# A change to a kernel

A Trainium2 kernel in raw Bass. Each change is traced through the code before it is run; then its result is given, and at the end why.

## The inputs

From the reference program:

~~~python
D_MODEL = 1024
BATCH = 1
SEQ = 256
DEPTH = 1
HEAD_DIM = 64
N_BRANCHES = 4
BRANCH_WIDTH = D_MODEL // 4
A_HEADS = BRANCH_WIDTH // HEAD_DIM
A_PATTERNS = ((128, 1), (512, 4), (2048, 16))
A_BLOCK = 128
B_HEADS = BRANCH_WIDTH // HEAD_DIM
B_LATENT = D_MODEL // 16
IDX_HEADS = 8
IDX_DIM = 32
TOPK_MAX = 256
TOPK_DIV = 4
Q_BLOCK = 128
C_HEADS = 4
C_KEY_DIM = 32
C_VAL_DIM = BRANCH_WIDTH // C_HEADS
C_GATE_RANK = 16
C_GATE_TAU = 16.0
C_CHUNK = 64
D_HEADS = 4
D_HEAD_SIZE = BRANCH_WIDTH // D_HEADS
D_DECAY_RANK = 16
D_ICLR_RANK = 16
D_GATE_RANK = 32
D_GN_EPS = 64e-5
D_IN_WIDTH = 3 * BRANCH_WIDTH + D_DECAY_RANK + D_ICLR_RANK + D_GATE_RANK
RPB_BUCKETS = 32
RPB_MAX_DIST = 2048
RPB_HEADS = A_HEADS + B_HEADS
MOE_GROUPS = 4
MOE_PER_GROUP = 8
MOE_EXPERTS = MOE_GROUPS * MOE_PER_GROUP
MOE_TOPK = 2
MOE_HIDDEN = 256
DN_ALPHA = (2 * DEPTH) ** 0.25
DN_BETA = (8 * DEPTH) ** -0.25
LN_EPS = 1e-5
IN_WIDTH = sum(w for _, w in IN_SPLITS)
DEPTH_2 = 2
GRID_W = 64
def setup_inputs(seed=0):
    out = dict(first_inputs(seed))
    for name, value in second_inputs(seed + 1).items():
        if name != "x":
            out[name + "_2"] = value
    return out
def setup_inputs(seed=0):
    import zlib
    import numpy as np
    out = dict(_drawn_inputs(seed))
    spreads = {}
    factors = {'b_kv_gain': 5.534,
     'c_a_up': 2.863,
     'c_norm_gain': 4.887,
     'd_w2': 4.626,
     'd_a0': 6.289,
     'd_k_k': 8.0,
     'd_k_a': 4.491,
     'd_gn_w': 6.473,
     'd_gn_b': 8.0,
     'ln_b': 3.063,
     'router_g_bias': 8.0,
     'router_e_bias': 7.97,
     'ctx_2': 5.646,
     'l0_q_gain_2': 8.0,
     'l0_k_gain_2': 8.0,
     'l0_rpb_2': 8.0,
     'l0_ln1_b_2': 2.796,
     'l0_conv_b_2': 8.0,
     'l0_ln2_b_2': 2.796,
     'l1_cq_gain_2': 8.0,
     'l1_ckv_gain_2': 8.0,
     'l1_w_uq_2': 5.625,
     'l1_ln1_b_2': 2.926,
     'l1_conv_b_2': 36.273,
     'l1_ln2_b_2': 2.868}
    for name, (base, spread) in spreads.items():
        noise = np.random.default_rng([zlib.crc32(name.encode()), seed]).standard_normal(out[name].shape)
        drawn = base * np.exp(spread * noise) if base else spread * noise
        out[name] = __import__('jax').numpy.asarray(drawn.astype(out[name].dtype))
    for name, factor in factors.items():
        out[name] = (out[name] * factor).astype(out[name].dtype)
    return out
~~~

## The kernel

This version passes the check below. Parts that the changes do not touch are left out, as marked.

~~~python
import math
from contextlib import ExitStack
import numpy as np
import concourse.bass as bass
from concourse import mybir
F32 = mybir.dt.float32
F32R = mybir.dt.float32r
ALU = mybir.AluOpType
ACT = mybir.ActivationFunctionType
AX = mybir.AxisListType
P = 128
D = 1024
KC = D // P
S = 256
NBANK = 8
RING = 6
SPLIT_RING = 3
BLOCKS = 8
TILE = BLOCKS * P
NP = 3
# ... lines 21 to 29 left out
ADA = 6 * D
# ... lines 31 to 45 left out
def stream_plan():
    order = [("in", 26), ("ada0", ADA // 128), ("ada1", ADA // 128), ("merge", 40), ("out", 8)]
# ... lines 48 to 50 left out
              ("l1downB", HF)]
    first, at = {}, 0
    for name, n in order:
        first[name] = at
# ... lines 55 to 60 stand in the diff
    for e in range(EXPERTS):
        tiles += [("gate", e), ("up", e)]
        if e:
            tiles.append(("down", e - 1))
    return tiles + [("down", EXPERTS - 1)]
def columns(items):
    at, out = 0, {}
    for name, n in items:
        out[name] = (at, n)
        at += n
    return out, at
# ... lines 72 to 86 left out
def build(nc, wall, consts, params, xin, ctxin, rpb_pad, out, upto=99):
    first, n_tiles, stage_tiles = stream_plan()
    split_order = [first[st] + n for st in SPLIT for n in range(stage_tiles[st])]
    split_at = {t: i for i, t in enumerate(split_order)}
    whole_at = {t: i for i, t in enumerate(t for t in range(n_tiles) if t not in split_at)}
    moe0 = first["moe"]
    split0 = split_at[moe0]
    def run_end(t):
        while t < n_tiles and (t in split_at) == ((t - 1) in split_at or t == 0):
            t += 1
        return t
    with ExitStack() as ctx:
        def sb(name, shape, dtype=F32):
            return ctx.enter_context(nc.sbuf_tensor(name, shape, dtype))
# ... lines 101 to 108 left out
        w_hi = sb("w_hi", [P, SPLIT_RING, TILE], F32R)
        w_lo = sb("w_lo", [P, SPLIT_RING, TILE], F32R)
# ... lines 111 to 126 left out
        ps = [ctx.enter_context(nc.psum_tensor(f"bank{b}", [P, 512], F32))[:, :] for b in range(NBANK)]
# ... lines 128 to 133 left out
        class Arena:
            def __init__(self, region, size, start=0, region_f32r=None):
                self.region, self.size, self.at, self.region_f32r = region, size, start, region_f32r
            def take_f32r(self, *shape):
                return self.take(*shape, region=self.region_f32r)
            def take(self, *shape, region=None):
                n = int(np.prod(shape))
                a = (self.region if region is None else region)[:, self.at:self.at + n]
                self.at += n
                assert self.at <= self.size, (self.at, self.size)
# ... lines 144 to 167 left out
        a1_common = a1.at
        dF = a1.take(7, S + 1)
        dF_end = a1.at
        bA = Arena(BIG, 12288)
        bias1 = bA.take(8, 2, S)
        att1_L = bA.take(3, S)
        att1_P = bA.take(NP, S)
        att1_PT = bA.take(NP, 2, P)
# ... lines 176 to 195 left out
        dU = Arena(BIG, 12288, bD.at)
# ... lines 197 to 207 left out
        assert max(aA.at, cU.at) <= arena_n - 2 * P
# ... lines 209 to 258 left out
        cq_hi, cq_lo = [ARR[:, a3.at + o:a3.at + o + 6 * S].rearrange("p (k t) -> p k t", k=6) for o in (0, 6 * S)]
# ... lines 260 to 268 left out
        scr_ada = nc.dram_tensor("ada_results", [2, 4, ADA], F32, kind="Internal").ap()
        scr_gate = nc.dram_tensor("gate_rows", [EXPERTS, S], F32, kind="Internal").ap()
        bank_ready = [sem(f"bank_ready{b}") for b in range(NBANK)]
        bank_free = [sem(f"bank_free{b}") for b in range(NBANK)]
# ... lines 273 to 279 left out
        att1, att2, att3 = [], [], []
        for br, (fq, fk, fv) in enumerate(((F["aq"], F["ak"], av), (F["bq"], None, vb))):
            for h in range(4):
                r = slice(64 * (h % 2), 64 * (h % 2) + 64)
                for i in range(2):
                    k = fk[r, h // 2, :] if br == 0 else F["ckv"][r, 0, :]
                    att1.append(spec(fq[r, h // 2, i * P:(i + 1) * P], k,
                                     [fv[:, t, h * 64:(h + 1) * 64] for t in range(2)],
                                     ysT[r, br, h // 2, i * P:(i + 1) * P], bias=bias1[:, 4 * br + h, i, :]))
        for h in range(16):
            r = slice(64 * (h % 2), 64 * (h % 2) + 64)
            for i in range(4):
# ... lines 292 to 298 left out
                if i < 2:
                    b = na_bias[:, h - 8, i, :] if h >= 8 else None
                    att2.append(spec(q[:, i * P:(i + 1) * P], kk, [V0[:, t, v0:v0 + 64] for t in range(4)], y, b, 512))
                else:
                    att2.append(spec(q[:, i * P:(i + 1) * P], kk[:, S:2 * S],
                                     [V0[:, t, v0:v0 + 64] for t in (2, 3)], y, None, S))
        for h in range(16):
            for i in range(2):
                att3.append(spec(q1[0:96, h, i * P:(i + 1) * P], kT1[0:96, h % 2, :],
# ... lines 308 to 310 left out
        def att_order(st, n):
            for i in range(n + NP):
                if st == "att3" and i % 2 == 0 and i < n:
                    yield ("kT", i // 2)
                if i < n:
                    yield (st, "S", i)
                if 0 <= i - NP + 1 < n:
# ... lines 318 to 323 stand in the diff
            return KC * "abcdef".index(which)
        FAM1 = ["N", "A", "GRB", "GAK", "GRK", "Vt", "Bt", "Kt"]
        FAM2 = ["D2", "D2t", "Z1", "W1", "D4", "D4t", "Z2", "W2", "D8", "D8t", "Z3", "W3", "Pm", "Pt", "P2t", "Y1", "T"]
        plan = []
        def add(*names):
            plan.extend(names)
        add(*[("in", b) for b in range(11)], "ckvms")
        add(*[("in", b) for b in range(11, 16)], "vb")
# ... lines 332 to 342 stand in the diff
            for what in ("X", "U", "Yc", "M"):
                if what == "M" and c == NCH - 1:
                    continue
                add((what, c, 0), (what, c, 1))
# ... lines 347 to 351 left out
        add(("rt", 0), ("rt", 1), "BANK4", "gateT")
        plan.append("MOE")
        add(("mean", "b"), ("var", "b"))
        L0_ORDER = [("l0in", m) for m in range(7)] + [("qms", m) for m in range(5)] \
# ... lines 356 to 362 stand in the diff
                add(("l0g", j), ("l0v", j))
            add(*[("l0down", half, m) for m in range(KC)])
        add(("mean", "d"), ("var", "d"))
# ... lines 366 to 372 stand in the diff
                add(("l1g", j), ("l1v", j))
            add(*[("l1down", half, m) for m in range(KC)])
# ... lines 375 to 380 stand in the diff
                continue
# ... lines 382 to 388 stand in the diff
        def bank(eng, name):
            b, use = job[name]
            eng.wait_ge(bank_ready[b], use)
            return ps[b]
        def evacuated(eng, name):
            b, use = job[name]
            eng.wait_ge(bank_free[b], use)
        def frees(ins, name):
            ins.then_inc(bank_free[job[name][0]], 1)
# ... lines 398 to 401 left out
        def _(sp):
# ... lines 403 to 407 left out
            while t < n_tiles:
                old = t - RING
                place = split_at if old in split_at else whole_at
                freed = w_split if old in split_at else w_free
# ... lines 412 to 420 left out
                while t < end:
# ... lines 422 to 429 left out
        def _(gp_):
# ... lines 431 to 440 left out
            for l in range(2):
                for g in range(ADA // 512):
                    evacuated(gp_, ("ada", l, g // 2, g % 2))
# ... lines 444 to 447 left out
                for part, mat in enumerate((ada_mat, ada_mat_lo)):
# ... lines 449 to 464 left out
                        gp_.dma_start(dst, src).then_inc(sem("na_bias"), 16)
        @block.tensor
        def _(pe):
# ... lines 468 to 474 stand in the diff
                if use > 1:
                    pe.wait_ge(bank_free[b], use - 1)
                return ps[b]
# ... lines 478 to 480 left out
            def note(ins, done):
                if done is not None:
                    ins.then_inc(bank_ready[job[done][0]], 1)
                elif state["pending"] is not None:
                    ins.then_inc(*state["pending"])
                    state["pending"] = None
            def release():
                if state["held"]:
                    free = w_used if state["tile"] in split_at else w_free
                    more = 0
                    if state["pending"] is not None:
                        assert state["pending"][0] is free
                        more = state["pending"][1]
                    state["pending"] = (free, state["held"] + more)
                    state["held"] = 0
            def tile(stage, n):
                t = first[stage] + n
                if t != state["tile"]:
                    if state["tile"] is not None:
                        assert t == state["tile"] + 1, (stage, n, state)
                        release()
                    if t in split_at:
                        pe.wait_ge(w_split, split_at[t] + 1)
                    else:
                        pe.wait_ge(w_ready[t % RING], 16 * (t // RING + 1))
                    state["tile"], state["held"] = t, 1
                if t in split_at:
                    return w_hi[:, split_at[t] % SPLIT_RING, :], w_lo[:, split_at[t] % SPLIT_RING, :]
                return ring[:, t % RING, :]
            def hold(stage, n0, n):
                ws = [tile(stage, n0)]
                for q in range(1, n):
                    t = first[stage] + n0 + q
# ... lines 514 to 516 left out
                state["tile"], state["held"] = first[stage] + n0 + n - 1, n
                return ws
            def held_last():
                pe.wait_ge(w_ready[state["tile"] % RING], 16 * (state["tile"] // RING + 1))
            def split_sum(o, a, b_, start, stop, done=None, **kw):
                for n, (l, r) in enumerate(((a[0], b_[1]), (a[1], b_[0]), (a[0], b_[0]))):
                    ins = nc.tensor.matmul(o, l, r, start=start and n == 0, stop=stop and n == 2, **kw)
                    if n == 2 and done is not None:
# ... lines 525 to 530 left out
            def split_linear(name, stage, n0, nk, x, o, each=None):
                for k in range(nk):
                    if each is not None:
                        pe.wait_ge(each[0], each[1] + k + 1)
                    w = tile(stage, (n0 + k) // BLOCKS)
                    split_product(o, w, (n0 + k) % BLOCKS, x[0][:, k, :],
                                  x[1][k] if isinstance(x[1], list) else x[1][:, k, :], k == 0, k == nk - 1,
                                  bank_ready[job[name][0]] if k == nk - 1 else None)
            def wblk(stage, n):
                return tile(stage, n // BLOCKS)[:, (n % BLOCKS) * P:(n % BLOCKS + 1) * P]
            def linear(name, stage, n0, nk, x, o=None, done=True):
                b = open_(name) if o is None else o
                for k in range(nk):
                    mm(b, wblk(stage, n0 + k), x(k), k == 0, k == nk - 1, name if done and k == nk - 1 else None)
# ... lines 545 to 552 stand in the diff
                        for k in range(2):
                            mm(b[0:64, :], ukv[2 + k][:, h * 64:h * 64 + 64],
                               ckv1[:, k, :], k == 0, k == 1, item if k == 1 else None)
                        if h == 15:
                            release()
                        continue
                    _, what, i = item
                    s = specs[i]
                    b = open_(item)
                    nk = s["nk"]
                    if what == "S":
                        before(i)
                        mm(b[:, 0:nk], s["q"], s["k"], done=item)
                    elif what == "T":
                        pe.wait_ge(sem("att_probs"), before_[st] + i + 1)
                        Pb = att1_P if st == "att1" else att2_P
                        for t in range(nk // P):
                            transpose(b[:, t * P:(t + 1) * P], Pb[:, i % NP, t * P:(t + 1) * P], ident,
                                      item if t == nk // P - 1 else None)
                    else:
                        evacuated(pe, (st, "T", i))
                        PT = att1_PT if st == "att1" else att2_PT
                        r0 = 64 * (s["o"].start_partition() // 64)
                        for t in range(nk // P):
                            mm(b[r0:r0 + 64, 0:P], s["v"][t], PT[:, i % NP, t, :], t == 0, t == nk // P - 1,
                               item if t == nk // P - 1 else None)
# ... lines 579 to 587 left out
            for n, name in enumerate(IN_BLOCKS):
# ... lines 589 to 600 left out
                if name == "iw":
                    b = open_(("in", n))
                    w = tile("in", n)
                    for t in range(2):
                        ts = slice(t * P, (t + 1) * P)
                        for k in range(KC):
                            cs = slice(k * P, k * P + 8)
                            split_sum(b[:, t * 8:(t + 1) * 8], (x_hi[:, k, ts], x_lo[k][:, ts]), (w[0][:, cs], w[1][:, cs]),
                                      k == 0, k == KC - 1,
                                      bank_ready[job[("in", n)][0]] if t == 1 and k == KC - 1 else None)
                elif name in ("cv0", "av0"):
                    bs = [open_(("in", n + t)) for t in range(2)]
                    for k in range(KC):
                        w = tile("in", n + k // 4)
                        cs = slice((k % 4) * S, (k % 4 + 1) * S)
                        for t in range(2):
                            ts = slice(t * P, (t + 1) * P)
                            split_sum(bs[t][:, 0:S], (x_hi[:, k, ts], x_lo[k][:, ts]), (w[0][:, cs], w[1][:, cs]),
                                      k == 0, k == KC - 1, bank_ready[job[("in", n + t)][0]] if k == KC - 1 else None)
# ... lines 620 to 624 left out
            for i in range(2):
                for q in range(4):
                    b = open_(("ix", i, q))
                    r = slice(32 * q, 32 * q + 32)
                    for m in range(2):
# ... lines 630 to 645 stand in the diff
                for m in range(2):
                    mm(b[:, m * S:(m + 1) * S], p_("lora")[r0:r0 + k, m * P:(m + 1) * P], small_act[r0:r0 + k, :],
                       done=name if m else None)
            b = open_("ca")
            mm(b[:, 0:S], p_("lora")[R_C:R_C + 16, 0:P], small_act[R_C:R_C + 16, :], done="ca",
               tile_position=(96, 0))
# ... lines 652 to 658 stand in the diff
            pe.wait_ge(sem("c_feat"), 1)
            for t in range(2):
                transpose(b[:, t * P:(t + 1) * P], C["kd"][:, t * P:(t + 1) * P], ident, "ckd" if t else None)
# ... lines 662 to 695 left out
            b = open_("kkn")
            pe.wait_ge(sem("d_kk_sq"), 1)
            mm(b, c_("blockones"), DD["t"].rearrange("p a b -> p (a b)"), done="kkn")
# ... lines 699 to 736 left out
            for c in range(NCH):
                def per_pair(what, terms):
                    for p in range(2):
                        b = open_((what, c, p))
                        r = slice(64 * p, 64 * p + 64)
                        for m in range(2):
                            ts = terms(r, m)
                            for n, (l, r_) in enumerate(ts):
# ... lines 745 to 772 left out
            for m in range(KC):
                for half in range(2):
                    b = open_(("gt", m, half))
                    for n in (2 * half, 2 * half + 1):
                        w = tile("merge", m * 5 + n)
                        for k in range(KC):
                            split_product(b[:, (n % 2) * S:(n % 2 + 1) * S], w, k, x_hi[:, k, :], x_lo[k], k == 0,
                                          k == KC - 1,
                                          bank_ready[job[("gt", m, half)][0]] if n % 2 and k == KC - 1 else None)
                for half in range(2):
                    b = open_(("br", m, half))
                    w = tile("merge", m * 5 + 4)
                    for n in (2 * half, 2 * half + 1):
                        if m == 0:
                            pe.wait_ge(sem("ys_split"), n + 1)
                        for k in range(2):
                            split_product(b[:, (n % 2) * S:(n % 2 + 1) * S], w, n * 2 + k, ys_hi[:, n, k, :],
                                          ys_lo[:, n, k, :], k == 0, k == 1,
                                          bank_ready[job[("br", m, half)][0]] if n % 2 and k == 1 else None)
# ... lines 792 to 805 left out
            def split_tile(n, r=None, last=False):
                i = split0 + n
                pe.wait_ge(w_split, i + 1 if r is None else r * 12 + (i + 1))
                state["pending"] = (w_used, 1)
                return w_hi[:, i % SPLIT_RING, :], w_lo[:, i % SPLIT_RING, :]
            def hidden(e_par, base, r=None):
                for part in range(2):
                    b = ps[2 * e_par + part]
                    for m in range(2):
                        n = base + 2 * part + m
                        w = split_tile(n, r)
                        if n == 0:
                            state["pending"] = None
# ... lines 819 to 822 left out
            def down(e_par, base, r=None, last=False):
                for k in range(2):
                    w = split_tile(base + k, r)
                    for m in range(KC):
                        split_product(ps[4 + m // 2][:, (m % 2) * S:(m % 2 + 1) * S], w, m, mh_hi[:, e_par, k, :],
                                      mh_lo[:, e_par, k, :], False, last and k == 1 and m % 2 == 1,
                                      sem("moe_down") if k == 1 and m == KC - 1 else None, skip_group_check=True)
            assert job["gateT"][0] >= 4 and len({job[("rt", t)][0] for t in range(2)} & {0, 1}) == 0
            for bb in range(2):
                pe.wait_ge(bank_free[bb], moe_uses[bb])
# ... lines 833 to 837 left out
            for bb in range(2, NBANK):
                pe.wait_ge(bank_free[bb], moe_uses[bb])
            for bb in range(4):
                mm(ps[4 + bb][:, :], c_("zeros"), con[:, 0:512], True, False, skip_group_check=True)
# ... lines 842 to 852 left out
            state["tile"], state["held"] = first["moe"] + stage_tiles["moe"] - 1, 1
# ... lines 854 to 858 left out
            for kind, n in L0_ORDER:
                if kind == "l0vals":
                    continue
# ... lines 862 to 869 left out
                elif n == 5:
                    b = open_(("l0in", n))
                    w = tile("l0in", n)
                    for t in range(4):
                        ts = slice(t * P, (t + 1) * P)
                        for k in range(KC):
                            cs = slice(k * P, (k + 1) * P)
                            last = t == 3 and k == KC - 1
                            split_sum(b[:, ts], (x[0][:, k, ts], x[1][:, k, ts]), (w[0][:, cs], w[1][:, cs]),
                                      k == 0, k == KC - 1, bank_ready[job[("l0in", n)][0]] if last else None)
# ... lines 880 to 882 left out
            bs = [open_(("l0vals", t)) for t in range(4)]
            for k in range(KC):
                w = tile("l0in", 14 + k // 2)
                cs = slice((k % 2) * 512, (k % 2 + 1) * 512)
                for t in range(4):
                    ts = slice(t * P, (t + 1) * P)
                    split_sum(bs[t], (x[0][:, k, ts], x[1][:, k, ts]), (w[0][:, cs], w[1][:, cs]), k == 0,
                              k == KC - 1, bank_ready[job[("l0vals", t)][0]] if k == KC - 1 else None)
# ... lines 891 to 896 left out
            attention("att2", att2, lambda i: None)
# ... lines 898 to 901 left out
            def ffn(l, n):
                x = in_split(n)
                u = [u_hi[:, :, 0:n], u_lo[:, :, 0:n]]
                for half, part in enumerate("AB"):
                    chunks = range(UP_A) if half == 0 else range(UP_A, FF)
                    for j in chunks:
                        for q, nm in enumerate((f"l{l}g", f"l{l}v")):
# ... lines 909 to 935 left out
            for m in range(8):
                b = open_(("uq", m))
                for q in range(2):
                    for k in range(6):
# ... lines 940 to 942 left out
                        split_product(b[:, q * S:(q + 1) * S], tile("l1uq", n // BLOCKS), n % BLOCKS, cq_hi[:, k, :],
                                      cq_lo[:, k, :], k == 0, k == 5,
                                      bank_ready[job[("uq", m)][0]] if q and k == 5 else None)
# ... lines 946 to 951 left out
            ukv = hold("l1ukv", 0, 4)
            for hf in range(2):
                for t in range(4):
                    b = open_(("v1", t, hf))
                    for k in range(2):
                        mm(b, ckv1[:, k, t * P:(t + 1) * P],
                           ukv[k][:, hf * 512:(hf + 1) * 512], k == 0, k == 1,
# ... lines 959 to 967 left out
            attention("att3", att3, before3, ukv)
# ... lines 969 to 976 left out
        def _(act):
            seq = [0]
            chain = sem("act_seq")
            def step(ins, name=None):
                if name is None:
# ... lines 982 to 993 left out
            fed = [0]
            def feed(stage, n):
                t = first[stage] + n
                upto_ = split_at[min(t + SPLIT_RING, run_end(t + 1 if t >= 0 else 1)) - 1] + 1
                for i in range(fed[0], upto_):
                    t = split_order[i]
                    act.wait_ge(w_ready[t % RING], 16 * (t // RING + 1))
                    if i >= SPLIT_RING:
# ... lines 1002 to 1010 stand in the diff
                        act.wait_ge(sem("att_negmax"), before_[st] + i + 1)
                        if i >= NP:
                            b, use = job[(st, "T", i - NP)]
                            act.wait_ge(bank_ready[b], use)
                        den = SV[:, 8 + i % 4:9 + i % 4]
                        nm = SV[:, i % 4:i % 4 + 1]
                        if s["bias"] is not None:
                            tell(f(Pb[:, i % NP, 0:nk], L[:, i % 3, 0:nk], ACT.Exp, bias=nm, accum_out=den), "att_exp")
                        else:
                            ins = f(Pb[:, i % NP, 0:nk], bank(act, (st, "S", i))[:, 0:nk], ACT.Exp, bias=nm,
                                    accum_out=den)
                            frees(ins, (st, "S", i))
                    j = i - NP + 1
                    if 0 <= j < n:
                        nk = specs[j]["nk"]
                        if j >= NP:
                            b, use = job[(st, "O", j - NP)]
                            act.wait_ge(bank_ready[b], use)
                        b = bank(act, (st, "T", j))
                        frees(f(PT[:, j % NP, 0:nk // P, :], b[:, 0:nk].rearrange("p (a b) -> p a b", b=P), ACT.Copy),
                              (st, "T", j))
            def layer_norm(which, n, gname, bname, dst, then=None):
# ... lines 1033 to 1038 left out
                for k in range(KC):
# ... lines 1040 to 1042 left out
                    if then is not None and k >= 2:
                        then(k - 2)
                if then is not None:
                    then(KC - 2)
                    then(KC - 1)
            def h_high(n, which):
                z, _ = ln_bufs(n)
# ... lines 1050 to 1056 left out
            for m in range(2):
                for nm in ("iq", "bq", "cg", "aq", "ak"):
                    dst[f"{nm}{m}"] = F[nm][:, m, :]
                for q, nm in enumerate(("dr", "dk", "dv")):
# ... lines 1061 to 1070 left out
            for n, name in enumerate(IN_BLOCKS):
# ... lines 1072 to 1105 left out
            def ada_rows_out(t):
                for q in range(2):
                    name = ("ada", t // (ADA // 1024), t % (ADA // 1024), q)
                    n = 2 * t + q
# ... lines 1110 to 1121 stand in the diff
                    ins = f(DZ[name[1]][:, m, :], b[:, m * S:(m + 1) * S], ACT.Sigmoid,
                            bias=p_("d_w0" if name == "dw" else "d_a0")[:, m:m + 1])
                    if m:
# ... lines 1125 to 1131 stand in the diff
            step(f(C["ab"], C["zb"], ACT.Abs))
            step(f(C["ab"], C["ab"], ACT.Exp, scale=-1.0))
            tell(f(C["ln"], C["ab"], ACT.Ln, bias=1.0), "c_softplus")
            act.wait_ge(sem("c_cum"), 1)
# ... lines 1136 to 1157 left out
            tell(f(DD["e1"], bank(act, "kkn").rearrange("p (a b) -> p a b", a=2), ACT.Sqrt), "d_kk_norm")
            frees(f(DD["e2"][:, 0, 0:1], DD["cum"][:, 0, 0:1], ACT.Copy), "kkn") if False else None
# ... lines 1160 to 1169 left out
            for fam in FAM2:
                if fam[0] in "ZW" or fam in ("Y1", "T"):
                    continue
# ... lines 1173 to 1211 left out
            def highs(c, n, r=None):
                for i in range(c, c + n):
                    need = 16 * ((moe0 + i) // RING + 1)
                    act.wait_ge(w_ready[(moe0 + i) % RING], need if r is None else r * (16 * 12 // RING) + need)
                    q = split0 + i
                    if q >= SPLIT_RING:
                        act.wait_ge(w_used, q - SPLIT_RING + 1 if r is None else r * 12 + (q - SPLIT_RING + 1))
                    f(w_hi[:, q % SPLIT_RING, :], ring[:, (moe0 + i) % RING, :], ACT.Copy).then_inc(w_high, 1)
# ... lines 1220 to 1232 left out
            def silu(par_, n):
                act.wait_ge(sem("moe_gate"), n + 1)
                f(m_sg[:, par_, :, :], ps[2 * par_].rearrange("p (a b) -> p a b", a=2), ACT.Silu)\
# ... lines 1236 to 1258 left out
            fed[0] = split0 + 6 * EXPERTS
# ... lines 1260 to 1265 left out
            for n in range(18):
# ... lines 1267 to 1270 left out
                if n >= 14:
                    feed("l0in", 17)
                    frees(f(V0[:, n - 14, P:], bank(act, ("l0vals", n - 14))[:, :], ACT.Copy), ("l0vals", n - 14))
                    continue
# ... lines 1275 to 1289 left out
            attention("att2", att2, att2_P, att2_PT, att2_L)
            def y_high(st, per, y, hi):
                for k in range(KC):
                    evacuated(act, (st, "O", per * (k + 1) - 1))
                    tell(f(hi[:, k, :], y[:, k, :], ACT.Copy), "y_high")
            def gated(name, l, n, stage=None):
                for m in range(KC):
                    if stage is not None:
# ... lines 1298 to 1303 left out
                    if m >= 2 or stage is not None and stage[-1] == "B":
                        act.wait_ge(sem("z_written"), z_n - 1)
                    g = 16 if stage is None else 40
# ... lines 1307 to 1312 left out
            y_high("att2", 8, yT0, y0_hi)
# ... lines 1314 to 1316 left out
            def ffn(l, n):
# ... lines 1318 to 1322 left out
                for half, part in enumerate("AB"):
                    chunks = range(UP_A) if half == 0 else range(UP_A, FF)
                    for j in chunks:
# ... lines 1326 to 1333 left out
                        while done <= j - 2:
# ... lines 1335 to 1340 left out
                    while done < (half + 1) * HF:
# ... lines 1342 to 1376 left out
            attention("att3", att3, att2_P, att2_PT, None)
            y_high("att3", 4, yT1, y1_hi)
# ... lines 1379 to 1384 left out
        def _(dve):
# ... lines 1386 to 1389 left out
            fed = [0]
            def low(i, t, r_need):
                dve.wait_ge(w_high, r_need)
                V.tensor_tensor(w_lo[:, i % SPLIT_RING, :], ring[:, t % RING, :],
                                w_hi[:, i % SPLIT_RING, :].bitcast(F32), ALU.subtract).then_inc(w_split, 1)
            def feed(stage, n):
                t = first[stage] + n
                upto_ = split_at[min(t + SPLIT_RING, run_end(t + 1 if t >= 0 else 1)) - 1] + 1
                for i in range(fed[0], upto_):
                    low(i, split_order[i], i + 1)
                fed[0] = max(fed[0], upto_)
            def rest(o, x, high):
                return V.tensor_tensor(o, x, high.bitcast(F32), ALU.subtract)
            def step(ins, name=None):
                if name is None:
# ... lines 1405 to 1408 left out
                    counts[name] = counts.get(name, 0) + 1
                    ins.then_inc(sem(name), 1)
                    dve.wait_ge(sem(name), counts[name])
# ... lines 1412 to 1420 stand in the diff
                        if h >= 2:
                            dve.wait_ge(bank_ready[job[(st, "S", i - 3)][0]], job[(st, "S", i - 3)][1])
                        frees(V.tensor_copy(kT1[0:64, h % 2, :], b[0:64, :]), ("kT", h))
                    if i < n:
                        s = specs[i]
                        nk = s["nk"]
                        b = bank(dve, (st, "S", i))
                        nm = SV[:, i % 4:i % 4 + 1]
                        if s["bias"] is not None:
                            if i >= 3 and counts_exp(specs, i - 3):
                                dve.wait_ge(sem("att_exp"), exp_before[st] + counts_exp(specs, i - 3))
                            nb = s["bias"].shape[1]
                            ins = V.tensor_tensor(L[:, i % 3, 0:nb], b[:, 0:nb], s["bias"], ALU.add)
                            if nk > nb:
                                ins = V.tensor_copy(L[:, i % 3, nb:nk], b[:, nb:nk])
                            frees(ins, (st, "S", i))
                            evacuated(dve, (st, "S", i))
                            tell(V.tensor_reduce(nm, L[:, i % 3, 0:nk], AX.X, ALU.max, negate=True), "att_negmax")
                        else:
                            tell(V.tensor_reduce(nm, b[:, 0:nk], AX.X, ALU.max, negate=True), "att_negmax")
                    j = i - 1
                    if 0 <= j < n:
                        s = specs[j]
                        if s["bias"] is not None:
                            dve.wait_ge(sem("att_exp"), exp_before[st] + counts_exp(specs, j))
                        else:
                            evacuated(dve, (st, "S", j))
                        rd = SV[:, 12 + j % 4:13 + j % 4]
                        tell(V.reciprocal(rd, SV[:, 8 + j % 4:9 + j % 4]), "att_recip")
                    j = i - NP - 1
                    if 0 <= j < n:
                        o = specs[j]["o"]
                        r0 = 64 * (o.start_partition() // 64)
                        frees(V.tensor_copy(o, bank(dve, (st, "O", j))[r0:r0 + 64, 0:P]), (st, "O", j))
                    j = i - 1
                    if 0 <= j < n:
                        s = specs[j]
                        dve.wait_ge(sem("att_recip"), counts["att_recip"])
                        tell(V.tensor_scalar(Pb[:, j % NP, 0:s["nk"]], Pb[:, j % NP, 0:s["nk"]], rd, None, ALU.mult),
                             "att_probs")
            def counts_exp(specs, i):
                return sum(s["bias"] is not None for s in specs[:i + 1])
            def layer_norm(which, n, eps, then=None):
# ... lines 1464 to 1477 left out
                for k in range(KC):
                    tell(V.tensor_tensor(z[:, k, :], z[:, k, :], lnst[:, 2, 0:n], ALU.mult), "scaled")
                    if then is not None and k:
                        then(k - 1)
                if then is not None:
# ... lines 1483 to 1537 left out
            for k in range(KEEP // 8):
                for i in range(2):
                    tell(V.max(top8[:, i, :], work[:, i, k % 2, :]), "top8")
                feed("ada0", 2 * k - 1)
# ... lines 1542 to 1545 left out
                feed("ada0", 2 * k)
                dve.wait_ge(sem("replaced"), 2 * k + 2)
            for i in range(2):
                step(V.tensor_scalar(selm[:, i, :], work[:, i, 0, :], -2e38, NEG, ALU.is_gt, ALU.mult))
            feed("ada0", 2 * (KEEP // 8))
# ... lines 1551 to 1558 stand in the diff
            step(V.tensor_scalar(C["zb"], c_z, p_("c_a_bias"), None, ALU.add), "c_zb")
            dve.wait_ge(sem("c_softplus"), 1)
            step(V.scalar_tensor_tensor(C["la"], C["zb"], 0.0, C["ln"], ALU.min, ALU.subtract))
            step(V.tensor_scalar(C["la"], C["la"], 1.0 / 16, None, ALU.mult))
# ... lines 1563 to 1600 left out
            evacuated(dve, "dw")
            evacuated(dve, "da")
            evacuated(dve, "dg")
# ... lines 1604 to 1621 left out
            frees(V.tensor_tensor(DD["kk"], DD["kk"], DD["e1"], ALU.mult), "kkn")
            evacuated(dve, "kkn")
# ... lines 1624 to 1648 left out
            for fam in FAM2:
                add_to = "Z" if fam[0] == "Z" else "W" if fam[0] == "W" else {"Y1": "Z", "T": "Y1"}.get(fam)
                for p in range(2):
                    r = slice(64 * p, 64 * p + 64)
                    if add_to is None and p == 1:
                        continue
                    b = bank(dve, (fam, p))[r, :].rearrange("p (a b) -> p a b", a=8)
                    if add_to is None:
# ... lines 1657 to 1708 left out
            for i in (12, 13, 14, 15, 8, 9, 10, 11, 0, 1, 2, 3, 4, 5, 6, 7):
                evacuated(dve, ("att1", "O", i))
# ... lines 1711 to 1714 left out
            for l in range(2):
# ... lines 1716 to 1721 left out
                for q, g in enumerate((8, 32)):
                    step(V.tensor_scalar(SC1[:, l, q, :, :], MOD[:, l, g:g + 8, :], 1.0, None, ALU.add), "mods")
            z, _ = ln_bufs(S)
# ... lines 1725 to 1766 left out
            def lows(c, n, r=None):
                for i in range(c, c + n):
                    q = split0 + i
                    low(q, moe0 + i, q + 1 if r is None else r * 12 + (q + 1))
# ... lines 1771 to 1806 left out
            def raw_hidden(par_, n):
                dve.wait_ge(sem("moe_gated"), n + 1)
                dve.wait_ge(sem("moe_up"), n + 1)
                V.tensor_tensor(m_t[:, par_, :, :], m_t[:, par_, :, :],
                                ps[2 * par_ + 1].rearrange("p (a b) -> p a b", a=2), ALU.mult)\
# ... lines 1812 to 1840 left out
            fed[0] = split0 + 6 * EXPERTS
            dve.wait_ge(sem("moe_down"), EXPERTS)
            for m in range(KC):
                step(V.scalar_tensor_tensor(z[:, m, :], X1[:, m, :], ALPHA1, ps[4 + m // 2][:, (m % 2) * S:(m % 2 + 1) * S],
# ... lines 1845 to 1848 left out
            def modulate(l, q, n, which):
                before = KC * (2 * l + q)
                hi, lo = in_split(n)
                zz, _ = ln_bufs(n)
                def chunk(k):
# ... lines 1854 to 1860 left out
                    if k:
                        dve.wait_ge(sem("h_high"), before + k)
# ... lines 1863 to 1897 left out
            def y_low(y, hi, lo, before):
                for k in range(KC):
                    dve.wait_ge(sem("y_high"), before + k + 1)
                    tell(rest(lo[:, k, :], y[:, k, :], hi[:, k, :]), "y_split")
            def residual(name, n, stage=None):
                zz, _ = ln_bufs(n)
# ... lines 1904 to 2075 left out
def lay_out(v):
# ... lines 2077 to 2136 left out
    ukv = v["l1_w_ukv_2"].reshape(2, P, 16, 2, 64)
# ... lines 2138 to 2205 left out
~~~

## The check

Each version is built for the chip and then run in the instruction-level simulator with its race detector on. The run must end, and the outputs must be finite and agree with the reference within bounds. A version can fail by a data race, a semaphore race, a deadlock, NaN or inf, wrong values, a read of memory that it has not written, or a refusal by the build. The simulator fills memory that was never written with NaN and refuses most reads of bytes that still belong to an earlier tile.

## Change 1, to the kernel above

~~~diff
--- before.py
+++ after.py
@@ -55,6 +55,9 @@
         at += n
     return first, at, dict(order)
 SPLIT = ("in", "ada0", "ada1", "merge", "out", "moe", "l0in", "l0out", "l0upA", "l0downA", "l0upB", "l0downB", "l1in", "l1uq", "l1out", "l1upA", "l1downA", "l1upB", "l1downB")
+ADA_GROUPS = 2 * ADA // 1024
+ADA_FIRST = 7
+ADA_STEP = 2
 UP_A = HF + 1
 def moe_tiles():
     tiles = []
@@ -318,6 +321,7 @@
                     yield (st, "T", i - NP + 1)
                 if 0 <= i - NP < n:
                     yield (st, "O", i - NP)
+                yield "STEP"
         before_ = {"att1": 0, "att2": len(att1), "att3": len(att1) + len(att2)}
         exp_before = {"att1": 0, "att2": len(att1), "att3": len(att1) + 16}
         def nth(which):
@@ -332,11 +336,12 @@
         add(*[("in", b) for b in range(16, 26)])
         add("t5")
         add(*[("ix", i, b) for i in range(2) for b in range(4)])
-        add(*[("ada", l, g, q) for l in range(2) for g in range(ADA // 1024) for q in range(2)])
-        add("dw", "da", "dg", "ca")
-        add(*att_order("att1", 16))
+        ada_jobs = [("ada", l, g, q) for l in range(2) for g in range(ADA // 1024) for q in range(2)]
+        add(*ada_jobs[:2 * ADA_FIRST])
+        add("dw", "da", "dg", "ca", "SIX_BANKS")
+        add(*[item for item in att_order("att1", 16) if item != "STEP"])
         add("ckd", *[("catt", h) for h in range(4)], *[("cupd", c) for c in range(3)], *[("co", hp, q) for hp in range(2) for q in range(2)], "coms")
-        add("kkn")
+        add("EIGHT_BANKS", "kkn")
         for fam in FAM1 + FAM2:
             add((fam, 0), (fam, 1))
         for c in range(NCH):
@@ -356,7 +361,7 @@
             + [("l0in", m) for m in range(7, 13)] + [("rope0", m) for m in range(5)] \
             + [("l0in", 13)] + [("l0vals", t) for t in range(4)]
         add(*L0_ORDER)
-        add(*att_order("att2", 64))
+        add(*[item for item in att_order("att2", 64) if item != "STEP"])
         add(*[("l0out", m) for m in range(KC)], ("mean", "c"), ("var", "c"))
         for half, chunks in enumerate((range(UP_A), range(UP_A, FF))):
             for j in chunks:
@@ -366,7 +371,7 @@
         add(*[("l1in", m) for m in range(9)], "cqms", "ckvms1")
         add("krope", *[("uq", m) for m in range(8)], *[("qrope", m) for m in range(8)])
         add(*[("v1", t, hf) for hf in range(2) for t in range(4)])
-        add(*att_order("att3", 32))
+        add(*[item for item in att_order("att3", 32) if item != "STEP"])
         add(*[("l1out", m) for m in range(KC)], ("mean", "e"), ("var", "e"))
         for half, chunks in enumerate((range(UP_A), range(UP_A, FF))):
             for j in chunks:
@@ -375,6 +380,7 @@
         add(("mean", "f"), ("var", "f"))
         job, at, uses = {}, 0, [0] * NBANK
         moe_uses = None
+        banks = NBANK
         for name in plan:
             if name == "MOE":
                 moe_uses = list(uses)
@@ -382,7 +388,17 @@
             if name == "BANK4":
                 at += -(at - 4) % NBANK
                 continue
-            b = at % NBANK
+            if name == "SIX_BANKS":
+                banks = NBANK - 2
+                for n, ada_job in enumerate(ada_jobs[2 * ADA_FIRST:]):
+                    b = banks + n % 2
+                    uses[b] += 1
+                    job[ada_job] = (b, uses[b])
+                continue
+            if name == "EIGHT_BANKS":
+                banks = NBANK
+                continue
+            b = at % banks
             uses[b] += 1
             job[name] = (b, uses[b])
             at += 1
@@ -468,7 +484,7 @@
             state = {"tile": None, "held": 1, "pending": None, "at": 0}
             def open_(name):
                 b, use = job[name]
-                while plan[state["at"]] in ("MOE", "BANK4"):
+                while plan[state["at"]] in ("MOE", "BANK4", "SIX_BANKS", "EIGHT_BANKS"):
                     state["at"] += 1
                 assert plan[state["at"]] == name, (plan[state["at"]], name)
                 state["at"] += 1
@@ -545,8 +561,12 @@
             def transpose(o, i, ident, done=None):
                 note(nc.tensor.transpose(o, i, ident), done)
             ident = c_("ident")
-            def attention(st, specs, before, ukv=None):
+            def attention(st, specs, before, ukv=None, between=None):
                 for item in att_order(st, len(specs)):
+                    if item == "STEP":
+                        if between is not None:
+                            between()
+                        continue
                     if item[0] == "kT":
                         h = item[1]
                         b = open_(item)
@@ -630,16 +650,28 @@
                         mm(b[:, m * S:(m + 1) * S], F["iq"][r, m, i * P:(i + 1) * P], F["ik"][r, 0, :],
                            done=("ix", i, q) if m else None)
             pe.wait_ge(sem("cond_split"), 1)
-            for l in range(2):
-                for g in range(ADA // 1024):
-                    bs = [open_(("ada", l, g, q)) for q in range(2)]
+            def ada_products():
+                for t in range(ADA_GROUPS):
+                    names = [("ada", t // (ADA // 1024), t % (ADA // 1024), q) for q in range(2)]
+                    if t < ADA_FIRST:
+                        bs = [open_(name) for name in names]
+                    else:
+                        bs = [ps[job[name][0]] for name in names]
+                        for name in names:
+                            pe.wait_ge(bank_free[job[name][0]], job[name][1] - 1)
                     for k in range(KC):
-                        w = tile(f"ada{l}", g * KC + k)
+                        w = tile("ada0", t * KC + k)
                         for q in range(2):
                             cs = slice(q * 512, (q + 1) * 512)
                             mm(bs[q], cond_st[:, k, :], w[1][:, cs], k == 0, False)
                             mm(bs[q], cond_st[:, k, :], w[0][:, cs], False, k == KC - 1,
-                               ("ada", l, g, q) if k == KC - 1 else None)
+                               names[q] if k == KC - 1 else None)
+                        yield
+            ada_tiles = ada_products()
+            def ada(n):
+                for _ in range(n):
+                    next(ada_tiles, None)
+            ada(ADA_FIRST * KC)
             pe.wait_ge(sem("small_act"), 4)
             for name, r0, k in (("dw", R_W, 16), ("da", R_A, 16), ("dg", R_G, 32)):
                 b = open_(name)
@@ -652,7 +684,8 @@
             for i in (24, 25):
                 evacuated(pe, ("in", i))
             evacuated(pe, "vb")
-            attention("att1", att1, lambda i: None)
+            attention("att1", att1, lambda i: None, between=lambda: ada(ADA_STEP))
+            ada(ADA_GROUPS * KC)
             if upto <= 1:
                 return
             b = open_("ckd")
@@ -1002,9 +1035,11 @@
                         act.wait_ge(w_used, i - SPLIT_RING + 1)
                     f(w_hi[:, i % SPLIT_RING, :], ring[:, t % RING, :], ACT.Copy).then_inc(w_high, 1)
                 fed[0] = max(fed[0], upto_)
-            def attention(st, specs, Pb, PT, L):
+            def attention(st, specs, Pb, PT, L, between=None):
                 n = len(specs)
                 for i in range(n + NP):
+                    if between is not None:
+                        between(i)
                     if i < n:
                         s = specs[i]
                         nk = s["nk"]
@@ -1110,12 +1145,12 @@
                     if n >= 4:
                         act.wait_ge(sem(f"ada_row_stored{n % 4}"), 16 * (n // 4))
                     frees(f(ada_rows[0:4, n % 4, :], bank(act, name)[0:4, :], ACT.Copy), name)
-            for t in range(2 * (ADA // 1024)):
-                feed("ada0", t * KC + 3)
-                if t:
-                    ada_rows_out(t - 1)
-                feed("ada0", t * KC + KC - 1)
-            ada_rows_out(2 * (ADA // 1024) - 1)
+            def ada(t):
+                for i in range(fed[0] - split_at[first["ada0"]], min(t + SPLIT_RING, ADA_GROUPS * KC)):
+                    if i >= KC and i % KC == 2:
+                        ada_rows_out(i // KC - 1)
+                    feed("ada0", i - SPLIT_RING + 1)
+            ada(ADA_FIRST * KC - 1)
             for name in ("dw", "da"):
                 b = bank(act, name)
                 for m in range(2):
@@ -1125,7 +1160,10 @@
                         frees(ins, name)
             frees(f(DZ["g"], bank(act, "dg").rearrange("p (a b) -> p a b", a=2), ACT.Copy), "dg")
             frees(f(c_z, bank(act, "ca")[:, 0:S], ACT.Copy), "ca")
-            attention("att1", att1, att1_P, att1_PT, att1_L)
+            attention("att1", att1, att1_P, att1_PT, att1_L,
+                      lambda i: ada(ADA_FIRST * KC + ADA_STEP * (i + 1) - SPLIT_RING))
+            ada(ADA_GROUPS * KC)
+            ada_rows_out(ADA_GROUPS - 1)
             if upto <= 1:
                 return
             act.wait_ge(sem("c_zb"), 1)
@@ -1412,9 +1450,11 @@
             def tell(ins, name):
                 counts[name] = counts.get(name, 0) + 1
                 ins.then_inc(sem(name), 1)
-            def attention(st, specs, Pb, L):
+            def attention(st, specs, Pb, L, between=None):
                 n = len(specs)
                 for i in range(n + NP + 1):
+                    if between is not None:
+                        between(i)
                     if st == "att3" and i % 2 == 0 and i < n:
                         h = i // 2
                         b = bank(dve, ("kT", h))
@@ -1551,8 +1591,9 @@
             dve.wait_ge(sem("bias1"), 32)
             for i in range(2):
                 step(V.tensor_tensor(bias1[:, 4:8, i, :], bias1[:, 4:8, i, :], bc(selm[:, i, :], 4), ALU.add))
-            feed("ada1", stage_tiles["ada1"] - 1)
-            attention("att1", att1, att1_P, att1_L)
+            feed("ada0", ADA_FIRST * KC - 1)
+            attention("att1", att1, att1_P, att1_L, lambda i: feed("ada0", ADA_FIRST * KC + ADA_STEP * (i + 1) - SPLIT_RING))
+            feed("ada0", ADA_GROUPS * KC - SPLIT_RING)
             if upto <= 1:
                 return
             evacuated(dve, "ca")
~~~

### Trace

1. The diff, in order.
- New constants: ADA_GROUPS = 2*6144//1024 = 12, ADA_FIRST = 7, ADA_STEP = 2.
- `att_order` yields "STEP" after each round.
- Plan: only the first 14 ada jobs stay in it. The other 10 alternate on banks 6 and 7 from "SIX_BANKS". Jobs from att1 to coms take `at % 6`, and "EIGHT_BANKS" restores 8 before kkn.
- "STEP" is filtered out of the plan for att1, att2 and att3.
- Bank table: handling of the two new markers. `open_` skips them.
- PE: `attention` gets `between`. The ada products become a generator: 56 tiles before dw, two tiles per att1 round, the rest after.
- ACT: `between` in attention. `ada(t)` feeds splits and evacuates ada rows. A last `ada_rows_out(11)` follows att1.
- DVE: `between`, with feeds in step with the above.

2. Tile indexing. `stream_plan` gives "in" 26 tiles and ada0 and ada1 48 each, adjacent. `tile("ada0", t * KC + k)` runs to 95, which is the last tile of ada1. The assertion `t == state["tile"] + 1` holds across the seam and at the following merge tile. PE rounds: 16+3 = 19 STEPs, 38 tiles. With the 56 before, 94 are done, and `ada(ADA_GROUPS * KC)` takes the last 2. The count closes.

3. Does a deferred tile release land on the wrong instruction? `tile()` puts the old tile's release in `pending`, and the next matmul without `done` carries it. In ada that is the `w[1]` matmul of the new tile, after all matmuls of the old one. The Trainium skill says that matmuls start and complete in program order, so w_used is not early.

4. Feeds on ACT. `ada(t)` runs i from `fed[0] - 26` to min(t+3, 96)-1, and `feed("ada0", i - SPLIT_RING + 1)` gives upto_ = 26+(i-2)+3, so exactly tile i is fed. Tile i waits for tile i-3 to be used. Rows of group g go out at i = 8g+10: i=10 group 0, i=50 group 5, i=58 group 6, i=90 group 10, then group 11 explicitly. PE reaches the end of group g with tiles up to 8g+7 fed, so within ada alone no cycle appears.

5. Late ada jobs. For t = 7, PE waits for `bank_free` of banks 6 and 7 at use-1, and bank 6 was last used by one of the jobs counted next. The plan before ada: in 0..10 is 11, ckvms 12, in 11..15 17, vb 18, in 16..25 28, t5 29, ix 37. So ada jobs hold at = 37..50, then dw 51, da 52, dg 53, ca 54, on banks 3, 4, 5, 6. ACT frees ca before its attention, so bank 6 is not the obstacle.

6. Banks of att1. After ca, at = 55 and banks = 6. S0 gets 55 % 6 = 1, S1 gets bank 2, S2 bank 3, T0 bank 4, S3 bank 5, T1 bank 0, O0 bank 1. In the steady state O(j+2) reuses the bank of O(j). DVE frees O(j) in its iteration j+4, which needs only S(j+4), and PE opens O(j+2) in round j+5. Six banks are enough in the middle and at the end (O14 reuses the bank of S15).

7. Who held banks 1 and 2 just before S0 and S1? Jobs at 49 and 50: 49 % 8 = 1 and 50 % 8 = 2. These are the 13th and 14th ada jobs, group 6, `("ada", 1, 0, 0)` and `("ada", 1, 0, 1)`. `open_` for S0 therefore executes `pe.wait_ge(bank_free[b], use - 1)` on bank 1, which demands that group 6, q = 0 has been evacuated.

8. Does ACT evacuate group 6 before att1? `ada(ADA_FIRST * KC - 1)` is ada(55): i goes up to min(58, 96)-1 = 57. The last i with i % 8 == 2 is 50, so the last rows out are group 5. Group 6 needs i = 58. Between this call and the attention stand the dw, da, dg and ca copies, none of which frees an ada bank. The removed code closed with `ada_rows_out(2 * (ADA // 1024) - 1)` before those copies, so every ada bank was released there. The new counterpart, `ada_rows_out(ADA_GROUPS - 1)`, stands after the attention and handles group 11.

9. Does the first `between` do it? For i = 0 the lambda gives 56 + 2*1 - 3 = 55. The range is then range(58, 58), empty: no rows out. For i = 1 it gives 57, range(58, 60), and i = 58 calls `ada_rows_out(6)`. That comes after the body of ACT iteration 0.

10. What does the body of iteration 0 need? `act.wait_ge(sem("att_negmax"), before_[st] + i + 1)`, value 1 for att1. DVE posts that increment after its iteration 0, which starts with `b = bank(dve, (st, "S", i))`, a wait for `bank_ready` of S0. DVE's own `between(0)` feeds nothing new either: feed 55 was done just before. S0 is a PE matmul standing behind the wait of step 7.

11. Can anything else raise bank_free[1] to use-1? Its increments come only from `frees` of that bank's jobs, one per use. The missing one belongs to group 6. The GPSIMD queue only waits on the bank (`evacuated(gp_, ...)`) and then stores rows. The generator's `ada(56)` has finished group 6 on PE, so its results are ready but uncollected. The cycle is complete: PE S0 waits for ACT rows 6, ACT rows 6 stand behind att_negmax 1, att_negmax 1 waits for DVE, and DVE waits for S0.

12. Sensitivity to the bank arithmetic: the two group 6 jobs are the 5th and 6th before S0, and the six banks reuse them at the very first att1 jobs. The count in step 5 uses contiguous printed plan lines.

13. A remaining place: the plan is 10 jobs shorter before rt, so rt's banks shift by two against the assertion on {0, 1}. The number of jobs in lines 347 to 351 is left out, so this cannot be settled. It would be a build refusal if it fell badly, and nothing printed shows that it does.

14. Weighing: tile order, feed counts and releases hold. The wait of S0 on bank 1 cannot be met on any schedule, because ACT's program order places the missing evacuation behind S0's own result. The forecast is a deadlock at the start of att1. The unseen assertion is the only plausible earlier failure.

Verdict before the run: it deadlocks (chance of passing: 4 in 100).

### Result

The version deadlocked.

~~~text
DeadlockException: Deadlock detected!
simulate(): machine quiescent with 23 timeline(s) still parked — deadlock:
  core 0 I-11442: parked on SemWait { wait: SyncWait { sync_type: semaphore, id: 195, ant_name: Some("att_negmax"), wait_mode: sem_ge_imm, wait_value: Some(1), wait_reg: None }, receive_overhead_ns: 8 }
  core 0 I-1394: parked on SemWait { wait: SyncWait { sync_type: semaphore, id: 109, ant_name: Some("bank_free1"), wait_mode: sem_ge_imm, wait_value: Some(7), wait_reg: None }, receive_overhead_ns: 29 }
  core 0 I-14678: parked on SemWait { wait: SyncWait { sync_type: semaphore, id: 101, ant_name: Some("bank_ready1"), wait_mode: sem_ge_imm, wait_value: Some(8), wait_reg: None }, receive_overhead_ns: 7 }
[cut]
~~~

## Trying a fix

Steps 7 to 11 found this fault. The tensor engine's `bank_free1` wait for 7 is step 7's missing evacuation of position 49. ScalarE's `att_negmax` wait for 1 and VectorE's `bank_ready1` wait for 8 are step 10's. Group 6 must leave before attention, exactly once.

~~~diff
--- before.py
+++ after.py
@@ -1148,8 +1148,9 @@
             def ada(t):
                 for i in range(fed[0] - split_at[first["ada0"]], min(t + SPLIT_RING, ADA_GROUPS * KC)):
-                    if i >= KC and i % KC == 2:
+                    if i >= KC and i % KC == 2 and i // KC != ADA_FIRST:
                         ada_rows_out(i // KC - 1)
                     feed("ada0", i - SPLIT_RING + 1)
             ada(ADA_FIRST * KC - 1)
+            ada_rows_out(ADA_FIRST - 1)
             for name in ("dw", "da"):
                 b = bank(act, name)
~~~

Tiles 0 to 55 need nothing from att1, so group 6 can be evacuated at once, and the skip at i = 58 keeps one release per use. In att1, tile 57+2i waits only for tile 54+2i, released in round i-1, and groups 7 to 11 find banks 6 and 7 free in turn. The risk is in left-out lines: buffers of the late products that att1 may overlap, and the merge feeds, which now start three tiles further back. Chance of passing: 84 in 100.

The patched version passed the check.

The run confirms that group 6 had to be evacuated earlier; the patched version was not run on a chip. The patch cures the fault and gives up group 6's delayed copy. "Must leave before attention" is too strong: `between(0)` would also do. "Waits only for tile 54+2i" omits `w_ready`. The try's "three tiles further back" is false: counted from the first ada tile, the last feeds before att1 used to reach tile 97, which is merge tile 1, and the feeds around att1 now end at tile 95. The merge feeds start two tiles further back. What these feeds and the late products' buffers meet in the left-out lines was a guess. The two edits were tested only together.

## Why change 1 failed

The rule is from the code: an engine reaches a later instruction only after its earlier wait is met. Before the change, all ada banks were released ahead of att1, so the copy running one group behind was harmless. A chip would hang too: the waits are real semaphore waits, and the Trainium skill's page on debugging hangs names an unsatisfiable set of waits as a cause (not run).

The trace in hindsight. Step 8 decided it, with steps 7, 9, 10 and 11 closing the cycle. Two wordings are false. Step 10 has "DVE posts that increment after its iteration 0", but the `tell(..., "att_negmax")` stands inside iteration 0, behind the wait for S0's bank. Step 6 has "which needs only S(j+4)", but before freeing O(j) that iteration also waits for `att_exp` of job j+3 and for O(j) itself. Neither changes the conclusion. Step 13 rested on left-out lines; that the program was built and simulated shows that the assertion on the rt banks held. The pass of the patched version supports the remaining schedule in the simulator.

To carry over. When a software-pipelined evacuation, one group behind, is split around another phase that reuses its banks, check that each group still held at the split is released before the evacuating engine's first wait that depends on a job that reuses one of that group's banks.
